# A change to a kernel

A Trainium2 kernel in raw Bass. Each change is traced through the code before it is run; then its result is given, and at the end why.

## The inputs

From the reference program:

~~~python
D_MODEL = 1024
BATCH = 1
SEQ = 512
DEPTH = 1
D_MIX = D_MODEL
D_REC = D_MIX // 2
D_ATT = D_MIX - D_REC
N_LRU_BLOCKS = 8
LRU_BLOCK = D_REC // N_LRU_BLOCKS
LRU_C = 8.0
CONV_WIDTH = 4
HEAD_DIM = 64
N_HEADS = D_ATT // HEAD_DIM
DILATED_PATTERNS = ((128, 1), (512, 4), (2048, 16))
ROPE_THETA = 10000.0
NORM_EPS = 1e-6
NEG_INF = -1e30
D_IN_PROJ = 2 * D_REC + 4 * D_ATT
SPLIT_IDX = (D_REC, 2 * D_REC, 2 * D_REC + D_ATT, 2 * D_REC + 2 * D_ATT, 2 * D_REC + 3 * D_ATT)
DEPTH_2 = 2
GRID_W = 64
CTX_LEN = 256
Q_BLOCK = 128
EPS = 1e-6
N_MOD = 6
A_HEADS = D_MODEL // 256
A_VDIM = 2 * HEAD_DIM
B_HEADS = D_MODEL // 128
B_KV_HEADS = B_HEADS // 4
B_GROUP = B_HEADS // B_KV_HEADS
A_Q = A_HEADS * 2 * HEAD_DIM
A_K = A_HEADS * 2 * HEAD_DIM
A_V = A_HEADS * A_VDIM
B_Q = B_HEADS * HEAD_DIM
B_K = B_KV_HEADS * HEAD_DIM
B_V = B_KV_HEADS * HEAD_DIM
EVEN_SPLITS = [A_Q, A_Q + A_K, A_Q + A_K + A_V, A_Q + A_K + A_V + B_Q, A_Q + A_K + A_V + B_Q + B_K]
MLA_NOPE = 64
def setup_inputs(seed=0):
    out = dict(first_inputs(seed))
    for name, value in second_inputs(seed + 1).items():
        if name != "x":
            out[name + "_2"] = value
    return out
def setup_inputs(seed=0):
    import zlib
    import numpy as np
    out = dict(_drawn_inputs(seed))
    spreads = {}
    factors = {'conv_b': 4.05,
     'b_rg_a': 8.0,
     'b_rg_x': 8.0,
     'b_ada_2': 4.578,
     'norm_mix_2': 3.808,
     'a_qk_norm_2': 6.244,
     'diff_lambda_2': 4.528,
     'a_subln_2': 2.972,
     'b_qk_norm_2': 8.0,
     'mla_q_norm_2': 8.0,
     'mla_kv_norm_2': 5.1,
     'mla_qk_norm_2': 8.0}
    for name, (base, spread) in spreads.items():
        noise = np.random.default_rng([zlib.crc32(name.encode()), seed]).standard_normal(out[name].shape)
        drawn = base * np.exp(spread * noise) if base else spread * noise
        out[name] = __import__('jax').numpy.asarray(drawn.astype(out[name].dtype))
    for name, factor in factors.items():
        out[name] = (out[name] * factor).astype(out[name].dtype)
    return out
~~~

## The kernel

This version passes the check below. Parts that the changes do not touch are left out, as marked.

~~~python
from contextlib import ExitStack
import numpy as np
import concourse.bass as bass
from concourse import mybir
ALU = mybir.AluOpType
ACT = mybir.ActivationFunctionType
F32 = mybir.dt.float32
I32 = mybir.dt.int32
U32 = mybir.dt.uint32
AX = mybir.AxisListType.X
D = 1024
NT = 512
# ... lines 13 to 32 left out
    ident = np.eye(128, dtype=np.float32)
# ... lines 34 to 36 left out
    sel = np.zeros((2, 3, 128), np.float32)
    sel[0, 0] = 1
    sel[1, 1] = 1
    sel[0, 2, 0:64] = 1
    sel[1, 2, 64:96] = 1
    half = np.arange(32, dtype=np.float32) / np.float32(32)
# ... lines 43 to 49 left out
        c_ = np.concatenate([np.cos(ar), np.cos(ar), np.cos(ac), np.cos(ac)], 1)
# ... lines 51 to 55 left out
class Queue:
    def __init__(self, engine, sem):
        self.e, self.sem, self.n, self.seen = engine, sem, 0, {}
    def wait(self, tokens):
        for t in tokens:
            if t is None:
                continue
            if isinstance(t, list):
                self.wait(t)
                continue
            sem, v = t
            if self.seen.get(sem.name, 0) < v:
                self.e.wait_ge(sem, v)
                self.seen[sem.name] = v
    def sig(self, ins):
        self.n += 1
        ins.then_inc(self.sem, 1)
        return (self.sem, self.n)
# ... lines 74 to 81 left out
        self.ap, self.ready, self.free = ap, None, []
def program(nc, T, out, stop=None):
    ctx = ExitStack()
    with ctx:
        def sem(name):
            return ctx.enter_context(nc.semaphore(name))
        V = Queue(nc.vector, sem("s_v"))
        S = Queue(nc.scalar, sem("s_a"))
        G = Queue(nc.gpsimd, sem("s_g"))
        PE = Queue(nc.tensor, sem("s_t"))
        SP = Queue(nc.sync, sem("s_sp"))
        v, s, g, pe = nc.vector, nc.scalar, nc.gpsimd, nc.tensor
        AR = ctx.enter_context(nc.sbuf_tensor("AR", [128, 207 * 256], F32))
        PS = ctx.enter_context(nc.psum_tensor("PS", [128, 8, 512], F32))
        psf = PS[:].rearrange("p b n -> p (b n)")
        B = [Cell(PS[:, i, :]) for i in range(8)]
# ... lines 98 to 100 left out
            def take(self, n, parts=128, dt=F32):
                a = AR[0:parts, self.at:self.at + n]
                self.at += n
                assert self.at <= self.end, (self.at, self.end)
                return a if dt == F32 else a.bitcast(dt)
        X = AR[:, 0:4096].rearrange("p (j d) -> p j d", j=4)
        CX = AR[:, 4096:6144].rearrange("p (j d) -> p j d", j=2)
        XALL = AR[:, 0:6144].rearrange("p (j d) -> p j d", j=6)
        GB = [AR[:, (24 + 4 * i) * 256:(28 + 4 * i) * 256] for i in range(4)]
        MS = Region(40, 4)
        ROWB = [Cell(AR[0:2, (44 + 4 * i) * 256:(48 + 4 * i) * 256]) for i in range(2)]
        M = Region(52, 11)
        XNB, HTB, FB = 63, 87, 111
# ... lines 114 to 121 left out
        def pump():
            while nxt[0] < len(plan):
# ... lines 124 to 127 left out
                SP.wait([c.free])
# ... lines 129 to 132 left out
                nc.sync.dma_start(dst, src).then_inc(slot_sem[slot], 16)
# ... lines 134 to 137 left out
        def want(key):
            if key not in loaded:
                pump()
            return loaded[key][0], loaded[key][1]
        def release(key, *toks):
            slot = loaded[key][2]
            SLOTS[slot].free = list(toks)
            busy[slot] = False
            pump()
# ... lines 147 to 167 left out
        six, two = list(range(6)), [0, 1]
        ada2 = T["w_ada_2"]
        def ada_loads(l, js, slots):
            w = T["w_ada"][0] if l < 0 else ada2[l]
            for j in js:
                for h in range(2):
                    cyc(("ada", l, j, h), colchunk(w, j * 1024 + h * 512, j * 1024 + h * 512 + 512), slots)
        EVEN_CH = [(0, 512), (512, 1024), (1024, 1536), (1536, 2048), (2048, 2304)]
# ... lines 176 to 191 left out
        for i in range(2):
            cyc(("wout", i), colchunk(T["w_out"][0], i * 512, i * 512 + 512), two)
        for i, (a, b) in enumerate(EVEN_CH):
# ... lines 195 to 203 stand in the diff
        add(("kvup",), (T["w_kv_up_2"][0], [128, 2048]), 1)
# ... lines 205 to 211 stand in the diff
        def small(dst, src, which=0):
            q = nc.scalar
            q.dma_start(dst, src).then_inc((d0, dtab)[which], 16)
            dn[which] += 16
# ... lines 216 to 221 stand in the diff
            if len(src.shape) == 3:
                src = src.rearrange("a b (r q) -> (a b r) q", q=128)
            elif len(src.shape) == 2:
                src = src.rearrange("a (r q) -> (a r) q", q=128)
            else:
                src = src.rearrange("(r q) -> r q", q=128)
# ... lines 228 to 237 stand in the diff
        small(inv, T["k_inv"][0].partition_broadcast(128), 1)
        pos_i = AR[0:4, (HTB + 20) * 256:(HTB + 20) * 256 + 128].bitcast(I32)
        pos_f = AR[0:4, (HTB + 20) * 256 + 128:(HTB + 20) * 256 + 256]
# ... lines 241 to 257 left out
        small1 = (dtab, dn[1])
# ... lines 259 to 264 left out
            return a
        def st_reset():
            st_at[0] = 0
# ... lines 268 to 273 stand in the diff
            t = V(waits, v.tensor_scalar, a, ss, scale, EPS, ALU.mult, ALU.add)
            t = S([t], s.activation, y, a, ACT.Ln)
            t = S([t], s.activation, y, y, ACT.Exp, scale=-0.5)
# ... lines 277 to 281 left out
        def silu_cols(dst, src, n, waits):
            a = st(n)
            t = S(waits, s.activation, a, src, ACT.Exp, scale=-1.0)
# ... lines 285 to 290 left out
        B[7].free = [t_col]
# ... lines 292 to 296 left out
        t_s1 = silu_cols(sl[:, 0:8], col("c", 0, 8), 8, [t_col])
# ... lines 298 to 301 left out
        t_s2 = V([t], v.tensor_copy, sl2[:, :, 1], a16[:, 8:16])
        MC = {j: M.take(16).rearrange("p (k m) -> p k m", m=2) for j in (0, 1, 3, 4)}
        mc_tok, mc_free = {}, {0: [], 1: [], 3: [], 4: []}
        MG = {1: M.take(16).rearrange("p (k m) -> p k m", m=2), 4: M.take(16).rearrange("p (k m) -> p k m", m=2)}
        gb_free = [[] for _ in range(5)]
        gb_tok = {}
        rowsem = [sem("s_r0"), sem("s_r1")]
        row_n = [0, 0]
# ... lines 310 to 337 stand in the diff
                    m = pe.transpose(B[bank].ap[:, 16 * k:16 * k + Mm], rb.ap[0:Mm, 128 * k:128 * k + 128],
                                     ident[0:Mm, 0:Mm])
                tp = PE.sig(m)
                rb.free = [tp]
                tv = V([tp, mc_free[j]], v.tensor_copy, MC[j][:, :, 0:Mm],
# ... lines 343 to 345 left out
                if j in (1, 4):
                    nm = "norm_pre" if l < 0 else ("norm_mix_2" if j == 1 else "norm_ffn_2")
                    gcol = col(nm, 0 if l < 0 else 8 * l, 8)
                    for m_ in range(Mm):
                        tv = V([tv, mc_free[j]], v.scalar_tensor_tensor, MG[j][:, :, m_], MC[j][:, :, m_], 1.0, gcol,
                               ALU.add, ALU.mult)
                    mc_tok[(l, j)] = tv
# ... lines 353 to 360 stand in the diff
                which = [(0, 0, 128)] if l < 0 else ([(1, 0, 128), (2, 1, 128)] if j == 2 else [(3, 2, 96)])
                for gi, si, np_ in which:
                    if l == 1 and gi == 2:
# ... lines 364 to 372 left out
        def norm_tokens(src, xn, nt, waits, free, dump=None):
            ss = st(nt)
            toks = []
            for j in range(nt):
                t = S([waits, free], s.activation, xn[:, j, :], src[:, j, :], ACT.Square, accum_out=ss[:, j:j + 1])
            y, ty = rstd(ss, nt, 1.0 / D, [t])
            for j in range(nt):
                if j % 2:
                    toks.append(S([ty, t], s.activation, xn[:, j, :], src[:, j, :], ACT.Copy, scale=y[:, j:j + 1]))
                else:
                    toks.append(V([ty, t, waits], v.tensor_scalar, xn[:, j, :], src[:, j, :], y[:, j:j + 1], None,
                                  ALU.mult))
            return toks
        def to_hT(xn, hT, parts, toks, sh, sc, banks, waits, free):
            n = 0
            out_t = []
            for c in range(8):
                for (j0, nj, m_) in parts:
                    b = B[banks[n % len(banks)]]
                    n += 1
                    PE.wait([b.free, toks])
                    for j in range(nj):
                        m = pe.transpose(b.ap[:, 128 * j:128 * j + 128], xn[:, j0 + j, 128 * c:128 * c + 128], ident)
                    tp = PE.sig(m)
                    dst = hT[:, c, 128 * j0:128 * (j0 + nj)]
                    if n % 2:
                        t = V([tp, waits, free], v.tensor_scalar, dst, b.ap[:, 0:128 * nj], sc[:, c, m_:m_ + 1],
                              sh[:, c, m_:m_ + 1], ALU.mult, ALU.add)
                    else:
                        t = S([tp, waits, free], s.activation, dst, b.ap[:, 0:128 * nj], ACT.Identity,
                              bias=sh[:, c, m_:m_ + 1], scale=sc[:, c, m_:m_ + 1])
                    b.free = [t]
                    out_t.append(t)
            return out_t
        def mm_group(b, ap, pairs, waits):
            PE.wait([b.free, waits])
            n = len(pairs)
            for k, (l_, r_) in enumerate(pairs):
                m = pe.matmul(ap, l_, r_, start=(k == 0), stop=(k == n - 1))
            return PE.sig(m)
# ... lines 413 to 415 left out
        f_waits = close_slots()
        XN6 = AR[:, XNB * 256:(XNB + 24) * 256].rearrange("p (j d) -> p j d", j=6)
        HT6 = AR[:, HTB * 256:(HTB + 24) * 256].rearrange("p (c t) -> p c t", c=8)
        HT4 = AR[:, HTB * 256:(HTB + 16) * 256].rearrange("p (c t) -> p c t", c=8)
        xn_t = norm_tokens(X, XN6, 4, small1, [])
        h_t = to_hT(XN6, HT4, [(0, 4, 0)], xn_t, MC[0], MG[1], [4, 5], [mc_tok[(-1, 0)], mc_tok[(-1, 1)]],
                    [rows_free])
        mc_free[0] = mc_free[1] = h_t
        def fbuf(i):
            return AR[:, (FB + 8 * i) * 256:(FB + 8 * i + 8) * 256].rearrange("p (j t) -> p j t", j=4)
        xa, ga, qT, kT, vv, gb, yaT, OO = (fbuf(i) for i in range(8))
        XN0 = XNB * 256
# ... lines 428 to 430 left out
        tp = PE([t, B[6].free], pe.transpose, B[6].ap[:, 0:4], pos_f, ident[0:4, 0:4])
        pcol = st(4)
        t = V([tp], v.tensor_copy, pcol, B[6].ap[:, 0:4])
        B[6].free = [t]
# ... lines 435 to 439 left out
        for dst, off, add_ in ((cosb, 0.25, TWO_PI / 4), (sinb, 0.0, 0.0)):
# ... lines 441 to 464 left out
        for n, (dst, ts) in enumerate(((xa, t_xa), (ga, t_ga))):
            w, tw = want(("win", n))
            for c in range(4):
# ... lines 468 to 470 left out
                t = S([tp, f_waits], s.copy, dst[:, c, :], b.ap)
# ... lines 472 to 495 left out
        LT = [[Cell(AR[:, XN0 + 2560 + 512 * (3 * i + j):XN0 + 3072 + 512 * (3 * i + j)]) for j in range(3)]
              for i in range(1)]
        A1, A2, A3 = (c.ap for c in LT[0])
# ... lines 499 to 505 stand in the diff
            t = V([t_xa[c], tprev], v.tensor_scalar, A1, x_, cw(3), col("conv_b", c), ALU.mult, ALU.add)
            for k in (2, 1, 0):
# ... lines 508 to 514 stand in the diff
                t = S([tp, tn, tprev], s.activation, dst, B[bb].ap, ACT.Exp, scale=-1.0, bias=nbias[:, c:c + 1])
                B[bb].free = [t]
                t = V([t], v.tensor_scalar, dst, dst, 1.0, None, ALU.add)
                tg.append(V([t], v.reciprocal, dst, dst))
            ti = V([tg[1]], v.tensor_tensor, A3, A3, A1, ALU.mult)
            t1 = S([tg[0], t_lc, tprev], s.activation, A4, A2, ACT.Tanh, scale=sp8[:, c:c + 1])
            t2 = S([t1], s.activation, A2, A2, ACT.Exp, scale=nsp8[:, c:c + 1])
            t = V([t1, tprev], v.tensor_scalar, A5, A4, 1.0, None, ALU.add)
            t = V([t], v.reciprocal, A5, A5)
            t = V([t], v.scalar_tensor_tensor, A5, A4, 2.0, A5, ALU.mult, ALU.mult)
            t = S([t], s.activation, A5, A5, ACT.Sqrt)
            t = V([t, ti], v.tensor_tensor, A3, A3, A5, ALU.mult)
            th = V([t, t2], v.tensor_tensor_scan, A1, A2, A3, 0.0, ALU.mult, ALU.add)
            t = S([t_ga[c], t], s.activation, A4, g_, ACT.Exp, scale=-1.0)
            t = V([t], v.tensor_scalar, A4, A4, 1.0, None, ALU.add)
            t = V([t], v.reciprocal, A4, A4)
            t = V([t], v.tensor_tensor, A4, A4, g_, ALU.mult)
            t = V([t, th], v.tensor_tensor, A4, A4, A1, ALU.mult)
            t2 = S([t], s.activation, xa[:, c, :], A4, ACT.Square)
            t = V([t], v.tensor_scalar, yaT[:, c, :], A4, col("norm_rec", c), None, ALU.mult)
            tp_[0] = [t, t2]
            t_ya.append([t, t2])
        def rope_pair(dst, src, cj, sj, nh, waits, free, tmp):
# ... lines 538 to 541 left out
            tv = tmp.rearrange("p (h e f) -> p h e f", e=2, f=32)
            ta = V([waits, free], v.tensor_tensor, dv[:, :, 0, :], sv[:, :, 0, :], cb, ALU.mult)
            tb = V([waits, free], v.tensor_tensor, dv[:, :, 1, :], sv[:, :, 1, :], cb, ALU.mult)
            tc = V([waits, free], v.tensor_tensor, tv[:, :, 0, :], sv[:, :, 1, :], sb, ALU.mult)
            td = V([waits, free], v.tensor_tensor, tv[:, :, 1, :], sv[:, :, 0, :], sb, ALU.mult)
            te = V([ta, tc], v.tensor_tensor, dv[:, :, 0, :], dv[:, :, 0, :], tv[:, :, 0, :], ALU.subtract)
# ... lines 548 to 576 stand in the diff
            w, tw = want(("win", n))
            for j in range(4):
# ... lines 579 to 584 stand in the diff
            release(("win", n), tp)
        def pipe(n, *stages):
            for i in range(n + len(stages) - 1):
                for k, f in enumerate(stages):
                    if 0 <= i - k < n:
# ... lines 590 to 596 stand in the diff
            for c in P + PTc:
                c.free = list(base)
            pend = {}
# ... lines 600 to 602 left out
            rd = st(8)
            sfree = {}
            def scores(i):
# ... lines 606 to 622 left out
                else:
                    t = V([tp, sfree.get(("m", i % 8))], v.tensor_reduce, nm, sp, AX, ALU.max, negate=True)
                    src = sp
                te = S([t, pc.free, sfree.get(("d", i % 8))], s.activation, pc.ap[:, 0:nk], src, ACT.Exp, bias=nm,
                       accum_out=den[:, i % 8:i % 8 + 1])
                if not masked:
                    B[p0].free = B[p0 + 1].free = [te]
                sfree[("m", i % 8)] = te
                tr = V([te, sfree.get(("r", i % 8))], v.reciprocal, rd[:, i % 8:i % 8 + 1],
# ... lines 632 to 646 stand in the diff
                                     pc.ap[:, 128 * k:128 * k + 128], ident)
                tp = PE.sig(m)
                pc.free = [tp]
# ... lines 650 to 655 left out
            def pv(i):
# ... lines 657 to 672 left out
                else:
                    t = V([tp, tr, u["ofree"]], v.tensor_scalar, u["out"], b.ap[:, 0:dv], rd[:, i % 8:i % 8 + 1],
                          None, ALU.mult)
                    sfree[("r", i % 8)] = t
# ... lines 677 to 683 stand in the diff
        units = []
        for h in range(8):
            r0, c = 64 * (h % 2), h // 2
            for j in range(4):
                units.append(dict(q=qT[r0:r0 + 64, c, 128 * j:128 * j + 128], k=kT[r0:r0 + 64, c, :],
                                  nk=128 * (j + 1), moff=384 - 128 * j, dv=64, ready=t_qk, vready=t_v,
# ... lines 690 to 714 stand in the diff
            b = B[4 + c % 2]
            PE.wait([b.free, t_yb])
# ... lines 717 to 729 left out
        tp = PE.sig(m)
        ssa = st(4)
# ... lines 732 to 737 stand in the diff
        ssm = st(8)
        t_mix = []
        for j in range(4):
            for h, (w, tw) in enumerate(((w0, tw0), (w1, tw1))):
# ... lines 742 to 746 left out
                dst = mixb[:, j, 512 * h:512 * h + 512]
                t = S([ta, tra], s.activation, dst, ba.ap, ACT.Copy, scale=ra_[:, j:j + 1])
# ... lines 749 to 759 stand in the diff
        t_x = []
        for j in range(4):
# ... lines 762 to 764 left out
        def finish(toks):
            so = sem("s_out")
            SP.wait([toks])
            nc.sync.dma_start(out[0].rearrange("(j p) d -> p j d", p=128), X).then_inc(so, 16)
            SP.wait([(so, 16)])
# ... lines 770 to 775 stand in the diff
        gath_n, scat_n = [0, 0], [0]
        rt_sem, hw_sem, xw_sem, xr_sem = sem("s_rt"), sem("s_hw"), sem("s_xw"), sem("s_xr")
        cnt = {"rt": 0, "hw": 0, "xw": 0, "xr": 0}
        def residual(y, dst, gate, tmp, waits, done_):
            t = V(waits, v.tensor_tensor, tmp, y.ap, gate, ALU.mult)
# ... lines 781 to 822 left out
        def moe(l, x_t, x_dram, gap):
            nts = 6 if l == 0 else 4
            R = 96 if l == 0 else 64
            XNv = XN6[:, 0:nts, :]
            S.wait([rt_free[0]])
            nc.scalar.dma_start(wrt, T["w_router_2"][l].rearrange("(k p) e -> p k e", p=128)).then_inc(rt_sem, 16)
            cnt["rt"] += 16
            t_rt = (rt_sem, cnt["rt"])
            SP.wait([x_t])
# ... lines 832 to 835 left out
            SP.wait([xn_t])
# ... lines 837 to 843 left out
            PE.wait([t_rt, h_t, b.free])
# ... lines 845 to 923 left out
            def gather(e):
                c_ = xs[e % 2]
                G.wait([c_.free, t_idx, t_hw])
# ... lines 927 to 931 left out
            def turn_x(e):
                c_, d_ = xs[e % 2], xsT[e % 2]
                d_.ready = []
                for hf in range(2):
                    b = tbank()
                    PE.wait([c_.ready, b.free])
# ... lines 938 to 973 left out
            def down(e, h):
# ... lines 975 to 984 left out
                PE.wait([tw, t, B[4].free, B[5].free])
# ... lines 986 to 1020 left out
            down(15, 1)
            mc_free[3] = mc_free[4] = [V.last, S.last]
# ... lines 1023 to 1035 stand in the diff
        gr_sem = sem("s_gr")
        S.wait([base0])
        nc.scalar.dma_start(grid, T["k_grid"]).then_inc(gr_sem, 16)
# ... lines 1039 to 1043 left out
        for i in range(4):
            t = V([tg_, (gr_sem, 16), base0], v.tensor_tensor, TBL[:, i, :, 0, :], gv[:, :, 0, :],
# ... lines 1046 to 1053 left out
        def swap_mul(dst, src, tab, nh, q_, waits):
# ... lines 1055 to 1062 left out
        STG = []
        for i in range(2):
            o_ = XN0 + 2048 * i
            c_ = Cell((AR[:, o_:o_ + 512], AR[:, o_ + 512:o_ + 1024], AR[:, o_ + 1024:o_ + 1536],
# ... lines 1067 to 1073 stand in the diff
            sc_i[0] += 1
            A_, U_, W_, q_ = c_.ap
            src = b.ap[:, 0:64 * nh]
            t = S([tp, c_.free], s.activation, A_[:, 0:64 * nh], src, ACT.Square)
            t = V([t], v.tensor_reduce, q_[:, 0:nh], A_[:, 0:64 * nh].rearrange("p (h f) -> p h f", f=64), AX,
                  ALU.add)
            r_, t = rstd(q_[:, 0:nh], nh, 1.0 / 64, [t], q_[:, 8:8 + 3 * nh])
            h3 = lambda a: a[:, 0:64 * nh].rearrange("p (h f) -> p h f", f=64)
            t = V([t], v.tensor_tensor, h3(A_), h3(src), r_.unsqueeze(2).broadcast_to([128, nh, 64]), ALU.mult)
            b.free = [t]
            if jt < 4:
                t1 = V([t, t_tbl], v.tensor_tensor, h3(U_), h3(A_),
                       TBL[:, tset, jt, 0, :].unsqueeze(1).broadcast_to([128, nh, 64]), ALU.mult)
                t2 = swap_mul(W_[:, 0:64 * nh], A_[:, 0:64 * nh], TBL[:, tset, jt, 1, :], nh, 16, [t])
                t = V([t1, t2], v.tensor_tensor, U_[:, 0:64 * nh], U_[:, 0:64 * nh], W_[:, 0:64 * nh], ALU.add)
            else:
                t = V([t, tg_], v.tensor_tensor, h3(U_), h3(A_),
                      gq4[:, tset, :].unsqueeze(1).broadcast_to([128, nh, 64]), ALU.mult)
            nb_ = nh // 2
            if nh == 2:
# ... lines 1094 to 1100 stand in the diff
            tp2 = PE.sig(m)
            c_.free = [tp2]
            t = S([tp2, base0], s.copy, QK[:, blk:blk + nb_, 128 * jt:128 * jt + 128],
# ... lines 1104 to 1133 stand in the diff
        units = []
        for j in range(6):
            k0, nk = (0, 768) if j < 4 else (512, 256)
# ... lines 1137 to 1159 left out
        PTb = [AR[:, H0 + 3072 + 768 * i:H0 + 3840 + 768 * i] for i in range(2)]
# ... lines 1161 to 1163 left out
        units = []
# ... lines 1165 to 1174 left out
            def f():
                t = S([oa_t, V.last], s.activation, sq, O6[:, j, 0:512], ACT.Square)
                V([t], v.tensor_reduce, ssA[:, 4 * j:4 * j + 4], sq.rearrange("p (h f) -> p h f", f=128), AX, ALU.add)
            return f
        ob_t = attention(units, Pb4, PTb, [PE.last, V.last, S.last], fill=[subln_sq(j) for j in range(6)])
# ... lines 1180 to 1187 left out
        OT = AR[:, F0:F0 + 6144].rearrange("p (c t) -> p c t", c=8)
        tmps = [AR[:, H0 + 512 * i:H0 + 512 * i + 512] for i in range(2)]
        x_t = outproj(O6, OT, 6, "oute", None, None, [oA, ob_t], [tg2, PE.last, V.last, S.last], gsc, tmps)
# ... lines 1191 to 1207 stand in the diff
        xn_t = norm_tokens(XALL, XN6, 6, [x_t, bs], bs)
        h_t = to_hT(XN6, HT6, [(0, 4, 0), (4, 2, 1)], xn_t, MC[0], MG[1], [4, 5],
                    [mc_tok[(1, 0)], mc_tok[(1, 1)]], bs)
        mc_free[0] = mc_free[1] = h_t
# ... lines 1212 to 1216 left out
        GRP = []
# ... lines 1218 to 1225 left out
        nc.scalar.dma_start(gmt, T["k_gridm"]).then_inc(gr_sem, 16)
# ... lines 1227 to 1240 left out
        w, tw = want(("odd",))
# ... lines 1242 to 1297 left out
        raw_done = [PE.last, V.last, S.last]
# ... lines 1299 to 1304 left out
        si = [0]
# ... lines 1306 to 1308 left out
        def up(gi, j, isq):
            G_ = GRP[gi % 2]
            qTg, kTg, Vg = G_.ap
# ... lines 1312 to 1318 stand in the diff
                hw_ = 96
            else:
                tp = mm_group(b, b.ap, [(ckT[:, 128 * j:128 * j + 128], wk[:, 512 * gi:512 * gi + 512])],
                              [twk, t_cT])
                hw_ = 128
            src = b.ap[:, 0:4 * hw_].rearrange("p (h f) -> p h f", h=4)
# ... lines 1325 to 1350 left out
            else:
                tv_ = V([G_.free], v.tensor_copy, Vg[:, j, :].rearrange("p (h f) -> p h f", h=4), src[:, :, 64:128])
# ... lines 1353 to 1359 stand in the diff
            c_.free = [tp2]
            dst = (qTg if isq else kTg)[:, :, 128 * j:128 * j + 128]
            t = S([tp2, G_.free], s.copy, dst, b2.ap[0:96, :].rearrange("p (h t) -> p h t", h=4))
            b2.free = [t]
# ... lines 1364 to 1371 stand in the diff
        PbM = [AR[:, H0 + 768 * i:H0 + 768 * i + 768] for i in range(4)]
        for gi in range(4):
            qTg, kTg, Vg = GRP[gi % 2].ap
            units = []
            for hh in range(4):
                for j in range(4):
                    units.append(dict(q=qTg[:, hh, 128 * j:128 * j + 128], k=kTg[:, hh, :], nk=768, dv=64,
                                      ready=grp_t[gi], vready=grp_t[gi],
# ... lines 1380 to 1386 stand in the diff
        OT4 = AR[:, F0:F0 + 4096].rearrange("p (c t) -> p c t", c=8)
        x_t = outproj(O4, OT4, 4, "outo", None, None, [ob_t], [PE.last, V.last, S.last], None, tmps)
# ... lines 1389 to 1406 stand in the diff
        arrays[f"in_{name}_dram"] = a
        T[name] = nc.dram_tensor(f"in_{name}_dram", a.shape, mybir.dt.from_np(a.dtype), kind="ExternalInput").ap()
# ... lines 1409 to 1418 stand in the diff
~~~

## The check

Each version is built for the chip and then run in the instruction-level simulator with its race detector on. The run must end, and the outputs must be finite and agree with the reference within bounds. A version can fail by a data race, a semaphore race, a deadlock, NaN or inf, wrong values, a read of memory that it has not written, or a refusal by the build. The simulator fills memory that was never written with NaN and refuses most reads of bytes that still belong to an earlier tile. The race detector takes semaphore waits and drains, with what follows from them, as order. Queue order serves between TensorE's matmuls and transposes, except in the row-tile case below; on another engine it does not order a compute instruction's write after an earlier compute instruction's read, whatever the distance. It also counts as data races, when nothing orders them, two engines on one PSUM bank and 32-partition quadrant, reads included; two matmuls from different row tiles of one tiling mode into one bank and quadrant; and two Pool instructions in which different Q7 cores both read or both write the same 16 partitions, the cores being counted from each operand's start partition. A wait on an engine's compute instruction covers its earlier compute instructions. Most reads of SBUF or PSUM bytes last written under another tensor's name are refused, padding included.

## Change 1, to the kernel above

~~~diff
--- before.py
+++ after.py
@@ -195,9 +195,11 @@
             cyc(("even", i), colchunk(T["w_in_even_2"][0], a, b), two)
         for i in range(2):
             cyc(("oute", i), colchunk(T["w_out_even_2"][0], i * 512, i * 512 + 512), two)
-        ada_loads(0, [3, 4, 5], two)
+        ada_loads(0, [3, 4], two)
+        ada_loads(0, [5], six)
+        ada_loads(1, [0, 1], six)
         expert_loads(0)
-        ada_loads(1, [0, 1, 2], six)
+        ada_loads(1, [2], six)
         cyc(("odd",), colchunk(T["w_in_odd_2"][0], 0, 416), two)
         NG = 4
         add(("qup",), colchunk(T["w_q_up_2"][0], 0, 1536), 0)
@@ -205,7 +207,8 @@
         rr[0] = 0
         for i in range(2):
             cyc(("outo", i), colchunk(T["w_out_odd_2"][0], i * 512, i * 512 + 512), two)
-        ada_loads(1, [3, 4, 5], two)
+        ada_loads(1, [3, 4], two)
+        ada_loads(1, [5], six)
         expert_loads(1)
         d0, dtab = sem("s_d0"), sem("s_dt")
         dn = [0, 0]
@@ -216,6 +219,8 @@
         ident = M.take(128)
         rows = AR[0:NROWS, HTB * 256:HTB * 256 + 128]
         small(ident, T["k_ident"])
+        sel = M.take(384, 2)
+        small(sel, T["k_sel"])
         at = 0
         for name, k in ROWS:
             src = T[name]
@@ -228,10 +233,9 @@
             small(rows[at:at + k, :], src)
             at += k
         small0 = (d0, dn[0])
+        SP.wait([small0])
         for j in range(4):
             small(X[:, j, :], T["x"][0, 128 * j:128 * j + 128, :], 1)
-        sel = M.take(384, 2)
-        small(sel, T["k_sel"], 1)
         mask = M.take(512)
         small(mask, T["k_mask"], 1)
         inv = M.take(32)
@@ -268,6 +272,7 @@
         zero1 = M.take(1)
         V([], v.memset, zero1, 0.0)
         pump()
+        s.preload_act_table_set("natural_log_exp_and_others")
         def rstd(ss, n, scale, waits, tmp=None):
             tmp = st(3 * n) if tmp is None else tmp
             a, y, b = tmp[:, 0:n], tmp[:, n:2 * n], tmp[:, 2 * n:3 * n]
@@ -310,28 +315,37 @@
         rowi = [0]
         npost_sem = sem("s_np")
         def ada(l, j, bank):
+            for f in ada_parts(l, j, bank):
+                f()
+        def ada_parts(l, j, bank):
             Mm = 1 if l < 0 else 2
             lhs = (lambda k: sl[:, k:k + 1]) if l < 0 else (lambda k: sl2[:, k, :])
-            i = rowi[0] % 2
-            rowi[0] += 1
-            rb = ROWB[i]
-            S.wait([rb.free])
-            src = (T["b_ada"] if l < 0 else T["b_ada_2"][l:l + 1])[:, j * 1024:j * 1024 + 1024]
-            if Mm == 2:
-                src = src.broadcast_to([2, 1024])
-            nc.scalar.dma_start(rb.ap[0:Mm, :], src).then_inc(rowsem[i], 16)
-            row_n[i] += 16
-            tv = None
-            for h in range(2):
+            box = {}
+            def half(h):
+                if h == 0:
+                    box["i"] = i = rowi[0] % 2
+                    rowi[0] += 1
+                    rb = ROWB[i]
+                    SP.wait([rb.free])
+                    src = (T["b_ada"] if l < 0 else T["b_ada_2"][l:l + 1])[:, j * 1024:j * 1024 + 1024]
+                    if Mm == 2:
+                        src = src.broadcast_to([2, 1024])
+                    nc.sync.dma_start(rb.ap[0:Mm, :], src).then_inc(rowsem[i], 16)
+                    row_n[i] += 16
+                    box["t"] = (rowsem[i], row_n[i])
+                rb = ROWB[box["i"]]
+                bk = B[(bank, 13 - bank)[h]]
                 w, tw = want(("ada", l, j, h))
-                PE.wait([tw, t_s1 if l < 0 else t_s2, B[bank].free])
+                PE.wait([tw, t_s1 if l < 0 else t_s2, small0, bk.free])
                 for k in range(8):
-                    m = pe.matmul(B[bank].ap[0:Mm, :], lhs(k), w[:, k, :], start=(k == 0), stop=(k == 7))
+                    m = pe.matmul(bk.ap[0:Mm, :], lhs(k), w[:, k, :], start=(k == 0), stop=(k == 7))
                 tp = PE.sig(m)
                 release(("ada", l, j, h), tp)
-                tv = V([tp, (rowsem[i], row_n[i])], v.tensor_tensor, rb.ap[0:Mm, 512 * h:512 * h + 512],
-                       rb.ap[0:Mm, 512 * h:512 * h + 512], B[bank].ap[0:Mm, :], ALU.add)
-                B[bank].free = [tv]
+                box["v"] = V([tp, box["t"]], v.tensor_tensor, rb.ap[0:Mm, 512 * h:512 * h + 512],
+                             rb.ap[0:Mm, 512 * h:512 * h + 512], bk.ap[0:Mm, :], ALU.add)
+                bk.free = [box["v"]]
+            return [lambda: half(0), lambda: half(1), lambda: ada_end(l, j, bank, Mm, ROWB[box["i"]], box["v"])]
+        def ada_end(l, j, bank, Mm, rb, tv):
             if j in (0, 1, 3, 4) and not (l < 0 and j == 2):
                 PE.wait([tv, B[bank].free])
                 for k in range(8):
@@ -353,8 +367,8 @@
             else:
                 if l < 0:
                     r2 = ROWB[rowi[0] % 2]
-                    S.wait([r2.free])
-                    nc.scalar.dma_start(r2.ap[0:1, :], T["norm_post"]).then_inc(npost_sem, 16)
+                    SP.wait([r2.free])
+                    nc.sync.dma_start(r2.ap[0:1, :], T["norm_post"]).then_inc(npost_sem, 16)
                     tv = V([tv, (npost_sem, 16)], v.tensor_tensor, rb.ap[0:1, :], rb.ap[0:1, :], r2.ap[0:1, :],
                            ALU.mult)
                     r2.free = [tv]
@@ -499,7 +513,7 @@
         A4 = AR[:, XN0 + 4096:XN0 + 4608]
         A5 = AR[:, XN0 + 4608:XN0 + 5120]
         t_ya, tp_ = [], [[xn_t, xnr]]
-        def lru(c):
+        def lru_a(c):
             tprev = tp_[0]
             x_, g_ = xa[:, c, :], ga[:, c, :]
             cw = lambda k: col("conv_w", 4 * k + c)
@@ -508,7 +522,10 @@
                 sh = 3 - k
                 t = V([t], v.scalar_tensor_tensor, A1[:, sh:], x_[:, 0:512 - sh], cw(k), A1[:, sh:], ALU.mult,
                       ALU.add)
-            txc = t
+            return t
+        def lru_b(c, txc):
+            tprev = tp_[0]
+            x_, g_ = xa[:, c, :], ga[:, c, :]
             tg = []
             for a, (dst, nbias, bb) in enumerate(((A2, nba, 4), (A3, nbx, 5))):
                 tp = PE([txc, B[bb].free, small1], pe.matmul, B[bb].ap, WAX[:, a, c, :], A1, start=True, stop=True)
@@ -548,29 +565,37 @@
             tf = V([tb, td], v.tensor_tensor, dv[:, :, 1, :], dv[:, :, 1, :], tv[:, :, 1, :], ALU.add)
             return [te, tf], td
         t_qk = []
+        def qk_turn(n, j, sg, dst, dstT, tq):
+            b2 = B[6 + j % 2]
+            PE.wait([tq, b2.free])
+            for c in range(4):
+                m = pe.transpose(b2.ap[:, 128 * c:128 * c + 128], dst[:, 128 * c:128 * c + 128], ident)
+            tp2 = PE.sig(m)
+            sg.free = [tp2]
+            t = S([tp2, f_waits], s.activation, dstT[:, :, 128 * j:128 * j + 128],
+                  b2.ap.rearrange("p (c t) -> p c t", c=4), ACT.Copy, scale=0.125 if n == 2 else 1.0)
+            b2.free = [t]
+            t_qk.append(t)
+        later, lru_x = [], {}
         for n, dstT in ((2, qT), (3, kT)):
             w, tw = want(("win", n))
             for j in range(4):
+                if j % 2 == 0:
+                    lc = 2 * (n - 2) + j // 2
+                    lru_x[lc] = lru_a(lc)
                 b = nb([0, 1, 2, 3])
                 tp = mm_group(b, b.ap, [(HT4[:, k, 128 * j:128 * j + 128], w[:, k, :]) for k in range(8)],
                               [tw, h_t])
+                while later:
+                    later.pop(0)()
                 sg = stg[j % 2]
                 dst, tmp = sg.ap[:, 0:512], sg.ap[:, 512:1024]
                 tq, tr = rope_pair(dst, b.ap, cosb[:, j, :], sinb[:, j, :], 8, [tp, t_rope],
                                    [sg.free, xnr], tmp)
                 b.free = [tr]
-                b2 = B[6 + j % 2]
-                PE.wait([tq, b2.free])
-                for c in range(4):
-                    m = pe.transpose(b2.ap[:, 128 * c:128 * c + 128], dst[:, 128 * c:128 * c + 128], ident)
-                tp2 = PE.sig(m)
-                sg.free = [tp2]
-                t = S([tp2, f_waits], s.activation, dstT[:, :, 128 * j:128 * j + 128],
-                      b2.ap.rearrange("p (c t) -> p c t", c=4), ACT.Copy, scale=0.125 if n == 2 else 1.0)
-                b2.free = [t]
-                t_qk.append(t)
+                later.append(lambda n=n, j=j, sg=sg, dst=dst, dstT=dstT, tq=tq: qk_turn(n, j, sg, dst, dstT, tq))
                 if j % 2:
-                    lru(2 * (n - 2) + j // 2)
+                    later.append(lambda lc=lc: lru_b(lc, lru_x[lc]))
             release(("win", n), tp)
         t_v, t_gb = [], []
         for n, dst, ts in ((4, vv, t_v), (5, gb, t_gb)):
@@ -579,6 +604,8 @@
                 b = nb([0, 1, 2, 3])
                 tp = mm_group(b, b.ap, [(HT4[:, k, 128 * j:128 * j + 128], w[:, k, :]) for k in range(8)],
                               [tw, h_t])
+                while later:
+                    later.pop(0)()
                 t = S([tp, f_waits], s.copy, dst[:, j, :], b.ap)
                 b.free = [t]
                 ts.append(t)
@@ -590,7 +617,7 @@
                         f(i - k)
         PB_ = [AR[:, HTB * 256 + 768 * i:HTB * 256 + 768 * i + 768] for i in range(4)]
         PTB = [AR[:, HTB * 256 + 768 * (4 + i):HTB * 256 + 768 * (5 + i)] for i in range(2)]
-        def attention(units, Pb, Ptb, base, masked=False, fill=()):
+        def attention(units, Pb, Ptb, base, masked=False, fill=(), pvb=None):
             fill = list(fill)
             P = [Cell(a) for a in Pb]
             PTc = [Cell(a) for a in Ptb]
@@ -632,15 +659,16 @@
                        den[:, i % 8:i % 8 + 1])
                 sfree[("d", i % 8)] = tr
                 pend[i] = (te, tr)
+            def mid(i):
+                if units[i].get("mix"):
+                    pend[i] = (units[i]["mix"](i, P[i % len(P)], P, rd, pend), pend[i][1])
             def turn(i):
                 u = units[i]
                 nk = u["nk"]
                 pc, ptc = P[i % len(P)], PTc[i % len(PTc)]
-                te, tr = pend[i]
-                if u.get("mix"):
-                    te = u["mix"](i, pc, P, rd, pend)
                 if u.get("skip"):
                     return
+                te, tr = pend[i]
                 PE.wait([te, B[4].free, B[5].free])
                 for k in range(nk // 128):
                     m = pe.transpose(PS[:, 4 + k // 4, 128 * (k % 4):128 * (k % 4) + 128],
@@ -677,7 +705,7 @@
                 b.free = [t]
                 done.append(t)
             done = []
-            pipe(n, scores, turn, pv, lambda i: fill and fill.pop(0)())
+            pipe(n, scores, mid, turn, pv, lambda i: fill and fill.pop(0)())
             while fill:
                 fill.pop(0)()
             return done
@@ -690,25 +718,31 @@
                                   v=lambda k, h=h: vv[:, k, 64 * h:64 * h + 64],
                                   out=OO[:, j, 64 * h:64 * h + 64], ofree=f_waits))
         stw = PE.last
-        att_t = attention(units, [AR[:, XN0 + 512 * i:XN0 + 512 * i + 512] for i in range(3)],
-                          [AR[:, XN0 + 1536 + 512 * i:XN0 + 2048 + 512 * i] for i in range(2)],
-                          [stw, V.last, S.last], masked=True)
-        ada(0, 0, 7)
-        ada(0, 1, 6)
-        ada(0, 2, 7)
+        t_sg = {}
+        def silu_gb(j):
+            tmp = YT[j % 2]
+            t = S([t_gb[j], stw, t_sg.get(j - 2)], s.activation, tmp, gb[:, j, :], ACT.Exp, scale=-1.0)
+            t = V([t], v.tensor_scalar, tmp, tmp, 1.0, None, ALU.add)
+            t = V([t], v.reciprocal, tmp, tmp)
+            t_sg[j] = V([t], v.tensor_tensor, gb[:, j, :], gb[:, j, :], tmp, ALU.mult)
+        YT = [AR[:, XN0 + 3072 + 512 * i:XN0 + 3584 + 512 * i] for i in range(2)]
+        att_t = attention(units, [AR[:, XN0 + 512 * i:XN0 + 512 * i + 512] for i in range(4)],
+                          [AR[:, XN0 + 2048 + 512 * i:XN0 + 2560 + 512 * i] for i in range(2)],
+                          [stw, V.last, S.last], masked=True,
+                          fill=[lambda j=j: silu_gb(j) for j in range(4)])
+        cxn_t = norm_tokens(CX, XN6[:, 4:6, :], 2, [small1], [V.last, S.last])
         ssb = st(4)
         t_yb = []
+        fl = ada_parts(0, 0, 7) + ada_parts(0, 1, 6) + ada_parts(0, 2, 7)
         for j in range(4):
-            tmp = AR[:, HTB * 256 + 512 * j:HTB * 256 + 512 * j + 512]
-            t = S([t_gb[j], PE.last], s.activation, tmp, gb[:, j, :], ACT.Exp, scale=-1.0)
-            t = V([t], v.tensor_scalar, tmp, tmp, 1.0, None, ALU.add)
-            t = V([t], v.reciprocal, tmp, tmp)
-            t = V([t], v.tensor_tensor, tmp, tmp, gb[:, j, :], ALU.mult)
-            t = V([t, att_t], v.tensor_tensor, OO[:, j, :], OO[:, j, :], tmp, ALU.mult)
-            t_yb.append(S([t], s.activation, tmp, OO[:, j, :], ACT.Square, accum_out=ssb[:, j:j + 1]))
+            tmp = AR[:, XN0 + 512 * j:XN0 + 512 * j + 512]
+            t = V([t_sg[j], att_t], v.tensor_tensor, OO[:, j, :], OO[:, j, :], gb[:, j, :], ALU.mult)
+            t_yb.append(S([t, PE.last], s.activation, tmp, OO[:, j, :], ACT.Square, accum_out=ssb[:, j:j + 1]))
         rb_, trb = rstd(ssb, 4, 1.0 / 512, [t_yb])
         for j in range(4):
             t_yb[j] = V([trb], v.tensor_scalar, OO[:, j, :], OO[:, j, :], rb_[:, j:j + 1], None, ALU.mult)
+        for f in fl[0:6]:
+            f()
         ybT = qT
         t_ybT = []
         for c in range(4):
@@ -732,6 +766,8 @@
         t = V([tp], v.tensor_copy, ssa, B[6].ap[:, 0:8].rearrange("p (j a) -> p j a", a=2)[:, :, 0])
         B[6].free = [t]
         ra_, tra = rstd(ssa, 4, 1.0 / 512, [t])
+        for f in fl[6:]:
+            f()
         w0, tw0 = want(("wout", 0))
         w1, tw1 = want(("wout", 1))
         mixb = AR[:, (FB + 16 + 8) * 256:(FB + 16 + 24) * 256].rearrange("p (j d) -> p j d", j=4)
@@ -749,11 +785,13 @@
                 ba.free = [t]
                 t = V([t, tb], v.tensor_tensor, dst, bb.ap, dst, ALU.add)
                 bb.free = [t]
-                tmp = AR[:, HTB * 256 + 512 * (h + 2):HTB * 256 + 512 * (h + 3)]
+                tmp = AR[:, XN0 + 2048 + 512 * h:XN0 + 2560 + 512 * h]
                 t2 = S([t], s.activation, tmp, dst, ACT.Square, accum_out=ssm[:, 2 * j + h:2 * j + h + 1])
                 t_mix.append(t2)
         release(("wout", 0), tb)
         release(("wout", 1), tb)
+        hc_t = to_hT(XN6, HT6, [(4, 2, 1)], cxn_t, MC[0], MG[1], [4, 5],
+                     [mc_tok[(0, 0)], mc_tok[(0, 1)]], [PE.last, V.last, S.last])
         ssm2 = st(4)
         t = V([t_mix], v.tensor_reduce, ssm2, ssm.rearrange("p (j a) -> p j a", a=2), AX, ALU.add)
         rm_, trm = rstd(ssm2, 4, 1.0 / D, [t])
@@ -770,6 +808,7 @@
         if stop == 1:
             finish(t_x)
             return
+        s.preload_act_table_set("natural_log_exp_and_others")
         F0 = FB * 256
         H0 = HTB * 256
         gath, scat = [sem("s_ga0"), sem("s_ga1")], sem("s_sc")
@@ -1023,13 +1062,8 @@
             return (scat, scat_n[0])
         MSC = M.take(104)
         close_slots()
-        cx_t = [small1]
-        xn_t = norm_tokens(X, XN6, 4, [t_x], [PE.last, V.last, S.last])
-        xn_t += norm_tokens(CX, XN6[:, 4:6, :], 2, [cx_t], [PE.last])
-        h_t = to_hT(XN6, HT6, [(0, 4, 0), (4, 2, 1)], xn_t, MC[0], MG[1], [4, 5],
-                    [mc_tok[(0, 0)], mc_tok[(0, 1)]], [PE.last, V.last, S.last])
-        mc_free[0] = mc_free[1] = h_t
         base0 = [PE.last, V.last, S.last, G.last]
+        xn_t = norm_tokens(X, XN6, 4, [t_x], base0)
         QK = AR[:, F0:F0 + 14 * 768].rearrange("p (b t) -> p b t", b=14)
         VV = AR[:, F0 + 10752:F0 + 14592].rearrange("p (j n) -> p j n", j=6)
         grid = AR[:, F0 + 14592:F0 + 15104]
@@ -1067,7 +1101,7 @@
                        AR[:, o_ + 1536:o_ + 1568]))
             c_.free = list(base0)
             STG.append(c_)
-        sc_i = [0]
+        sc_i, ht_i = [0], [0]
         t_QK, t_VV = [], []
         def headnorm(b, ncol, nh, jt, tset, blk, tp):
             c_ = STG[sc_i[0] % 2]
@@ -1094,7 +1128,10 @@
                 V([t], v.tensor_copy, U_[:, 128:192], U_[:, 64:128])
                 t = V([t], v.tensor_copy, U_[:, 192:256], U_[:, 0:64])
                 nb_ = 2
-            b2 = B[6 + sc_i[0] % 2]
+            return lambda: headturn(c_, U_, nb_, jt, blk, t)
+        def headturn(c_, U_, nb_, jt, blk, t):
+            b2 = B[6 + ht_i[0] % 2]
+            ht_i[0] += 1
             PE.wait([t, b2.free])
             for k in range(nb_):
                 m = pe.transpose(b2.ap[:, 128 * k:128 * k + 128], U_[:, 128 * k:128 * k + 128], ident)
@@ -1104,30 +1141,56 @@
                   b2.ap[:, 0:128 * nb_].rearrange("p (k t) -> p k t", k=nb_))
             b2.free = [t]
             t_QK.append(t)
-        pend_hn = []
+        turns = []
         bq = 0
-        for i, (a0, a1) in enumerate(EVEN_CH):
-            w, tw = want(("even", i))
-            for j in range(6):
-                b = B[bq % 4]
-                bq += 1
-                tp = mm_group(b, b.ap[:, 0:a1 - a0], [(HT6[:, k, 128 * j:128 * j + 128], w[:, k, :]) for k in range(8)],
-                              [tw, h_t])
-                while len(pend_hn) > (0 if i == 2 else 1):
-                    pend_hn.pop(0)()
-                if i == 2:
-                    t = S([tp, base0], s.copy, VV[:, j, 0:512], b.ap)
-                    b.free = [t]
-                    t_VV.append(t)
-                elif i == 4:
-                    t = S([tp, base0], s.copy, VV[:, j, 512:640], b.ap[:, 128:256])
-                    t_VV.append(t)
-                    pend_hn.append(lambda b=b, j=j, tp=[tp, t]: headnorm(b, 128, 2, j, 3, 12, tp))
-                else:
-                    ts_, bk = {0: (0, 0), 1: (1, 4), 3: (2, 8)}[i]
-                    pend_hn.append(lambda b=b, j=j, tp=tp, ts_=ts_, bk=bk: headnorm(b, 512, 8, j, ts_, bk, tp))
-            release(("even", i), tp)
-        for f in pend_hn:
+        order = [(0, 4), (0, 5), (1, 4), (1, 5), None] + [(0, j) for j in range(4)] + [(1, j) for j in range(4)]
+        order += [(i, j) for i in (2, 3, 4) for j in range(6)]
+        wt = {}
+        early = []
+        for step in order:
+            if step is None:
+                h_t = to_hT(XN6, HT6, [(0, 4, 0)], xn_t, MC[0], MG[1], [4, 5],
+                            [mc_tok[(0, 0)], mc_tok[(0, 1)]], base0)
+                mc_free[0] = mc_free[1] = h_t + hc_t
+                for c_ in STG:
+                    c_.free = [PE.last]
+                for f in early:
+                    if len(turns) > 1:
+                        turns.pop(0)()
+                    turns.append(f())
+                early = None
+                continue
+            i, j = step
+            a0, a1 = EVEN_CH[i]
+            if i not in wt:
+                wt[i] = want(("even", i))
+            w, tw = wt[i]
+            b = B[bq % 4]
+            bq += 1
+            tp = mm_group(b, b.ap[:, 0:a1 - a0], [(HT6[:, k, 128 * j:128 * j + 128], w[:, k, :]) for k in range(8)],
+                          [tw, hc_t if j > 3 else h_t])
+            if i == 2:
+                t = S([tp, base0], s.copy, VV[:, j, 0:512], b.ap)
+                b.free = [t]
+                t_VV.append(t)
+                f = None
+            elif i == 4:
+                t = S([tp, base0], s.copy, VV[:, j, 512:640], b.ap[:, 128:256])
+                t_VV.append(t)
+                f = lambda b=b, j=j, tp=[tp, t]: headnorm(b, 128, 2, j, 3, 12, tp)
+            else:
+                ts_, bk = {0: (0, 0), 1: (1, 4), 3: (2, 8)}[i]
+                f = lambda b=b, j=j, tp=tp, ts_=ts_, bk=bk: headnorm(b, 512, 8, j, ts_, bk, tp)
+            if early is not None:
+                early.append(f)
+            else:
+                if len(turns) > (1 if f else 0):
+                    turns.pop(0)()
+                if f:
+                    turns.append(f())
+            if (i < 2 and j == 3) or (i >= 2 and j == 5):
+                release(("even", i), tp)
+        for f in turns:
             f()
         O6 = XN6
         o_w = [PE.last, V.last, S.last]
@@ -1191,17 +1254,16 @@
         if stop == 2:
             finish(x_t)
             return
-        for j in (3, 4, 5):
+        for j in (3, 4):
             ada(0, j, 6 + j % 2)
-        sc_t = moe(0, x_t, T["x_rows"], [])
+        sc_t = moe(0, x_t, T["x_rows"], ada_parts(0, 5, 7) + ada_parts(1, 0, 6) + ada_parts(1, 1, 7))
         SP.wait([sc_t])
         nc.sync.dma_start(XALL, T["x_rows"].rearrange("(j p) d -> p j d", p=128)).then_inc(xr_sem, 16)
         x_t = [(xr_sem, 16)]
         if stop == 3:
             finish(x_t)
             return
-        for j in (0, 1, 2):
-            ada(1, j, 6 + j % 2)
+        ada(1, 2, 6)
         close_toks = close_slots()
         bs = [PE.last, V.last, S.last, G.last, sc_t]
         st_reset()
@@ -1312,7 +1374,7 @@
             c_ = STM[si[0] % 2]
             si[0] += 1
             A_, U_, W_, q_ = c_.ap
-            b, b2 = B[6 + si[0] % 2], B[6 + si[0] % 2]
+            b = B[7]
             if isq:
                 tp = mm_group(b, b.ap[:, 0:384], [(cqT[:, c, 128 * j:128 * j + 128], wq[:, c, 384 * gi:384 * gi + 384])
                                                   for c in range(2)], [twq, t_cT])
@@ -1353,7 +1415,12 @@
                 b.free = [tv_]
                 t = V([t_kr], v.tensor_copy, Uv[:, :, 64:96], krn[:, j, :].unsqueeze(1).broadcast_to([128, 4, 32]))
                 grp_t[gi].append(tv_)
-            PE.wait([t, tn_, b2.free])
+            return lambda: up_turn(gi, j, isq, c_, U_, [t, tn_])
+        def up_turn(gi, j, isq, c_, U_, t):
+            G_ = GRP[gi % 2]
+            qTg, kTg, Vg = G_.ap
+            b2 = B[6]
+            PE.wait([t, b2.free])
             for h in range(4):
                 m = pe.transpose(b2.ap[0:96, 128 * h:128 * h + 128], U_[:, 96 * h:96 * h + 96], ident)
             tp2 = PE.sig(m)
@@ -1364,8 +1431,14 @@
             grp_t[gi].append(t)
         def up_group(gi):
             grp_t[gi] = []
-            return [lambda gi=gi, j=j: up(gi, j, False) for j in range(6)] + \
-                   [lambda gi=gi, j=j: up(gi, j, True) for j in range(4)]
+            box = []
+            def step(j, isq):
+                if box:
+                    box.pop(0)()
+                if j is not None:
+                    box.append(up(gi, j, isq))
+            return [lambda j=j, q=q: step(j, q) for j, q in
+                    [(j, False) for j in range(6)] + [(j, True) for j in range(4)] + [(None, None)]]
         for f in up_group(0):
             f()
         ob_t = []
@@ -1380,7 +1453,7 @@
                                       v=lambda k, hh=hh, Vg=Vg: Vg[:, k, 64 * hh:64 * hh + 64],
                                       out=O4[:, j, 256 * gi + 64 * hh:256 * gi + 64 * hh + 64], ofree=raw_done))
             fl = up_group(gi + 1) if gi < 3 else []
-            ob_t += attention(units, PbM, PTb, [raw_done, PE.last, V.last, S.last], fill=fl)
+            ob_t += attention(units, PbM, PTb, [raw_done, PE.last, V.last, S.last], fill=fl, pvb=5)
             GRP[gi % 2].free = [PE.last]
         release(("qup",), PE.last)
         release(("kvup",), PE.last)
@@ -1389,18 +1462,16 @@
         if stop == 4:
             finish(x_t)
             return
-        for j in (3, 4, 5):
+        for j in (3, 4):
             ada(1, j, 6 + j % 2)
-        sc_t = moe(1, x_t, out.rearrange("a t d -> (a t) d"), [])
+        sc_t = moe(1, x_t, out.rearrange("a t d -> (a t) d"), ada_parts(1, 5, 7))
         SP.wait([sc_t])
 _INS = ['x', 'c', 'positions', 'w_ada', 'b_ada', 'norm_pre', 'norm_post', 'w_in', 'conv_w', 'conv_b', 'w_rg_a',
         'b_rg_a', 'w_rg_x', 'b_rg_x', 'lru_lambda', 'norm_rec', 'norm_att', 'w_out', 'c_2', 'ctx_2', 'c_ctx_2',
         'w_ada_2', 'b_ada_2', 'norm_mix_2', 'norm_ffn_2', 'w_in_even_2', 'a_qk_norm_2', 'diff_lambda_2',
         'a_subln_2', 'b_qk_norm_2', 'w_out_even_2', 'w_in_odd_2', 'mla_q_norm_2', 'w_q_up_2', 'mla_kv_norm_2',
         'w_kv_up_2', 'mla_qk_norm_2', 'w_out_odd_2', 'w_router_2', 'w_exp_gate_2', 'w_exp_up_2', 'w_exp_down_2']
-def build(inputs, stop=None):
-    import concourse.bacc as _bacc
-    nc = _bacc.Bacc("TRN2", target_bir_lowering=False, num_devices=1)
+def declare(nc, inputs):
     arrays, T = {}, {}
     for name, a in [(n, inputs[n]) for n in _INS] + list(constants().items()):
         a = np.ascontiguousarray(a)
@@ -1409,10 +1480,12 @@
     out = nc.dram_tensor("out_0_dram", (1, NT, D), F32, kind="ExternalOutput").ap()
     T["h_rows"] = nc.dram_tensor("h_rows", (NA, D), F32, kind="Internal").ap()
     T["x_rows"] = nc.dram_tensor("x_rows", (NA, D), F32, kind="Internal").ap()
-    program(nc, T, out, stop)
-    return nc, arrays
+    return T, out, arrays
 def kernel(**inputs):
+    import concourse.bacc as _bacc
     from concourse.bass_utils import run_bass_kernel_spmd as _run
-    nc, arrays = build(inputs)
+    nc = _bacc.Bacc("TRN2", target_bir_lowering=False, num_devices=1)
+    T, out, arrays = declare(nc, inputs)
+    program(nc, T, out)
     r = _run(nc, [arrays], core_ids=[0])
     return r.results[0]["out_0_dram"]
~~~

### Trace

1. Hunks in order.
- Load plan: ada (0,5), (1,0), (1,1) and (1,5) move to the six-slot lists, next to `expert_loads`.
- `sel` moves from `dtab` to `d0`; `SP.wait([small0])` is added before the X loads.
- `preload_act_table_set` is called twice.
- `ada` becomes `ada_parts`: two halves on banks (bank, 13-bank), row DMA on SP, then `ada_end`.
- `lru` splits into `lru_a` (conv into A1) and `lru_b` (gates, scan).
- q/k turn and `lru_b` are deferred through `later`.
- `attention` gains a `mid` stage and the unused argument `pvb`.
- `silu_gb` works in place on gb; P and PT buffers, squares and YT move inside XN0.
- Context tokens get norm and hT early (`cxn_t`, `hc_t`); the even projection is reordered with `early` and `turns`.
- moe receives ada parts as `gap`; `up` defers `up_turn` and uses fixed banks 7 and 6.
- `declare` replaces `build`.

2. Load plan against use. Ada (0,3) and (0,4) are still called before moe, then parts 0,5 / 1,0 / 1,1 go in as gap, then ada (1,2). The plan lists them in that order, except for how gap interleaves with the experts. The lines of moe that consume `gap` and the slot opening are left out, so this order cannot be decided here.

3. `sel`. Is every reader ordered after its DMA? It now counts in `d0`, and `PE.wait([tw, ..., small0, bk.free])` precedes every ada matmul. `small0` is taken after all `d0` loads with the full total, which is the only count that means that everything has landed, as the Trainium skill's DMA page requires. The region total is unchanged. Closed.

4. `ada_parts`. For bank 7: half 0 uses B[7], half 1 uses B[6]. Half 0 sets `bk.free` to the V add, half 1 likewise. `ada_end` gets `box["v"]`, evaluated when the third lambda runs, and `PE.wait([tv, B[bank].free])` precedes the transposes. The row DMA waits `rb.free` on SP, and `box["t"]` carries the DMA count to the V add. Could SP block for ever? Each token waited on comes from an instruction issued earlier in the Python order, so no cycle forms from these lines.

5. `lru_a` and `lru_b`: which buffers? `A1, A2, A3 = (c.ap for c in LT[0])` with `for i in range(1)`: there is one A1 for all channels. `lru_a(c)` writes it, first with `V([t_xa[c], tprev], v.tensor_scalar, A1, x_, ...)`, where `tprev = tp_[0]`, and then with three shifted multiply-adds. `lru_b` reads A1 in the gate matmuls `PE([txc, B[bb].free, small1], pe.matmul, B[bb].ap, WAX[:, a, c, :], A1, ...)`, in `ti` (A3 times A1), and then overwrites it with the scan. `tp_[0]` is updated only at the end of `lru_b`.

6. Run the loop by hand, n = 2, `later` empty.
- j=0: lc=0, `lru_a(0)` writes A1; matmul; nothing popped; rope 0; later = [turn 0].
- j=1: matmul; pop turn 0; rope 1; later = [turn 1, lru_b(0)].
- j=2: the test `if j % 2 == 0` stands at the top, so lc=1 and `lru_a(1)` is issued now. Only after the following `mm_group` does `while later:` pop turn 1 and `lru_b(0)`.
So `lru_a(1)` is issued on V before `lru_b(0)` has been issued at all.

7. Does anything keep `lru_a(1)` away from A1 until channel 0 has been used? Its waits are `t_xa[1]` and `tprev`. `tp_[0]` is still `[xn_t, xnr]`, since `lru_b(0)` has not run. The earlier conv of channel 0 is simply overwritten. There is no second copy of A1: `lru_x` holds only tokens.

8. Does anything order the matmuls of `lru_b(0)` against the writes of `lru_a(1)`? V issues lru_a(0), rope 0, rope 1, lru_a(1), the V instructions of lru_b(0), rope 2. The gate matmul waits `txc = lru_x[0]`, the last conv token of channel 0, so V's count there lies before rope 1. PE's greatest printed V wait by then is turn 1's `PE.wait([tq, b2.free])`, with tq from rope 1, still before `lru_a(1)`. The matmul group of j=2 waits the bank's `b.free`, which is at most rope 1's `tr` or an older evacuation. Banks 4 and 5 were last freed by older instructions, and `small1` is a DMA count. No wait reaches a token of `lru_a(1)`.

9. In the other direction, V does not wait for the gate matmul before `lru_a(1)`: the matmul is issued later. So the V writes of A1 in `lru_a(1)` and the PE reads of A1 in `lru_b(0)` run on two engines with no order either way. The architecture page of the Trainium skill states that engines run independently and synchronise only through semaphores, and that such concurrent access is a hazard. The race detector counts this as a data race on SBUF.

10. Values too: whatever the timing, `ti` runs on V after `lru_a(1)`, so for channel 0 it multiplies by channel 1's conv output. The same recurs: `lru_b(1)` is appended at j=3 and popped in n=3, j=0, after `lru_a(2)`; `lru_b(2)` is popped after `lru_a(3)`. Only `lru_b(3)`, popped in the n=4 loop, reads its own conv, though its own A1 was also exposed: `lru_a(3)` finished before `lru_b(2)` put its scan into A1. Recurrent outputs are therefore wrong as well, behind the race.

11. Remaining places, briefly. `turn 0` popped at j=1 frees stg[0] before rope 2 reuses it: `sg.free = [tp2]` is set before rope 2 reads `sg.free`, so this one is sound.

12. `silu_gb` buffers: YT lies at XN0+3072 to XN0+4096, past P (0 to 2048) and PT (2048 to 3072), and each reuse waits `t_sg.get(j - 2)`. The norm of CX writes XN6 rows 4 and 5, XN0+4096 to 6144, after `[V.last, S.last]`, clear of P, PT, YT and the later squares at XN0+2048 to 3072.

13. Even projection: `early` groups 0,4 / 0,5 / 1,4 / 1,5 take banks 0 to 3, read only token columns 512 to 767 of HT6 and wait `hc_t`; the four headnorms run after `to_hT`, so banks are freed before reuse at step (0,0). `c_.free = [PE.last]` follows the last hT transposes, which read XN6. Nothing suspicious remains there.

14. `up` with B[7] and `up_turn` with B[6]: each uses its cell's free list, and the deferred turn runs before the next `up`. Does attention share those banks? The lines are left out.

15. Weighing. The fault in steps 6 to 9 sits early in the program, is independent of the left-out lines, and holds on every schedule: two engines, one buffer, no ordering wait. The wrong values of step 10 come from the same line but would be seen only in the output comparison, after the race detector. Build problems in moe's unseen gap handling are possible but unsupported. The forecast is a data race on A1 between the Vector conv of the next channel and the gate matmul of the previous one.

Verdict before the run: it fails with a data race (chance of passing: 3 in 100).

### Result

The version failed with a data race.

~~~text
RaceCondition: Single-core race (core 0)
READ(AR) without proper synchronization with prior op WRITE(AR) which is DVE instruction #104, but this READ is only synchronized with DVE instructions through #103.
Prior Instruction I-579 : DVE TensorScalarPtr out=[dt.float32@AR_set+18688:[[52992, 128], [1, 512]]] in=[dt.float32@AR_set+28928:[[52992, 128], [1, 512]], dt.float32@AR_set+14894:[[52992, 128], [1, 1]], dt.float32@AR_set+14898:[[52992, 128], [1, 1]]] op0=AluOpType.mult reverse0=False op1=AluOpType.add reverse1=False apply_transpose=False is_tensor_scalar_addr=False is_scalar_tensor_tensor=False is_tensor_tensor_scan=False negate_second_output=False  update:S[s_v]++1
Current Instruction I-604 :  PE Matmult wait:S[s_dt]>=304 out=[dt.float32@PS_set+2048:[[4096, 128], [1, 512]]] in=[dt.float32@AR_set+18688:[[52992, 128], [1, 512]], dt.float32@AR_set+26368:[[52992, 128], [1, 128]]] start_tensor_calc=True stop_tensor_calc=True tile_size=(128, 128) tile_position=(0, 0)  update:S[s_t]++1
~~~

## Trying a fix

Steps 6 to 8 found this. DVE #104 (I-579) is the first conv write of `lru_a(1)` to A1, AR+18688; I-604 is the gate matmul of `lru_b(0)`, ordered only through #103. The repair must issue each `lru_a` after the preceding `lru_b`.

~~~diff
--- before.py
+++ after.py
@@ -581,7 +581,4 @@
             w, tw = want(("win", n))
             for j in range(4):
-                if j % 2 == 0:
-                    lc = 2 * (n - 2) + j // 2
-                    lru_x[lc] = lru_a(lc)
                 b = nb([0, 1, 2, 3])
                 tp = mm_group(b, b.ap, [(HT4[:, k, 128 * j:128 * j + 128], w[:, k, :]) for k in range(8)],
@@ -589,4 +586,7 @@
                 while later:
                     later.pop(0)()
+                if j % 2 == 0:
+                    lc = 2 * (n - 2) + j // 2
+                    lru_x[lc] = lru_a(lc)
                 sg = stg[j % 2]
                 dst, tmp = sg.ap[:, 0:512], sg.ap[:, 512:1024]
~~~

At j=2 the pops now issue `lru_b(0)` before `lru_a(1)`, whose `tprev` then names channel 0's last tokens, and these follow the gate matmuls and the scan. Channels 2 and 3 get the same order, which also cures the values of step 10. No buffer or count changes. The risk is a second fault, hidden so far, in the moved XN0 buffers, the early context path or the left-out moe code. Chance of passing: 72 in 100.

The patched version passed the check.

The run confirms the cause and passes the outputs too; the patched version was not run on a chip. The patch cures the fault and keeps the split: `lru_b` and the turns are still deferred behind a matmul group. It gives up queueing each convolution ahead of the popped work. "The repair must issue each `lru_a` after the preceding `lru_b`" is too strong: separate A1 buffers with their own waits could also serve.

## Why change 1 failed

The check's rule decides: on two engines, a read needs a wait that covers the earlier write of the same bytes. In the unchanged kernel `lru(c)` was one function, and `tprev` carried the previous channel's end into the next convolution. By the code a chip is harmed: V's own queue puts channel 1's convolution into A1 before channel 0's `ti` uses it.

The trace in hindsight. Steps 5 to 9 decided it.

Step 1 is false in "(1,0), (1,1) and (1,5) move to the six-slot lists": (1,0) and (1,1) were already loaded with `six` and only move ahead of `expert_loads(0)`. Of those named, (0,5) and (1,5) change lists.

Step 10 is false in "Only `lru_b(3)`, popped in the n=4 loop, reads its own conv": `lru_b(2)`'s scan writes A1 after `lru_a(3)`, so `lru_b(3)` reads channel 2's scan.

The race ended the failing run before step 10's values could be compared. The order of the patched version removes them too. Steps 2 and 14 left doubts on unprinted lines; the patched version keeps those parts and passes the check.

To carry over. When a function is split and its second half deferred, check each buffer that both halves use. A later first half that writes the same bytes must be issued after the deferred half that still uses them, and must be ordered after its last uses there. A copy per call in flight, each reused only under that rule, serves as well.
